# A change to a kernel

A Trainium2 kernel in raw Bass. Each change is traced through the code before it is run; then its result is given, and at the end why.

## The inputs

From the reference program:

~~~python
D_MODEL = 1024
BATCH = 1
SEQ = 256
DEPTH = 2
DEC_BATCH = 8
DEC_SEQ = 4
PAST_LEN = 256
PAGE_SIZE = 128
POOL_WIDTH = D_MODEL // 4
POOL_WINDOWS = (2, 4, 8, 16)
POOL_GROUPS = len(POOL_WINDOWS)
POOL_GROUP_WIDTH = POOL_WIDTH // POOL_GROUPS
POOL_BUF = max(POOL_WINDOWS) - 1
CONV_WIDTH = D_MODEL // 4
CONV_K = 31
CONV_BUF = CONV_K - 1
ATT_HEADS = 4
ATT_HEAD_DIM = D_MODEL // 8
ATT_WIDTH = ATT_HEADS * ATT_HEAD_DIM
ROT_DIM = ATT_HEAD_DIM // 4
ROPE_THETA = 500000.0
MOBA_BLOCK = 256
MOBA_TOPK = 3
MOBA_QUERY_ROWS = 128
MIX_WIDTH = POOL_WIDTH + CONV_WIDTH + ATT_WIDTH
IN_WIDTH = POOL_WIDTH + 2 * CONV_WIDTH + 3 * ATT_WIDTH
N_MEM = 256
MEM_HEADS = 4
MEM_HEAD_DIM = D_MODEL // MEM_HEADS
D_FF = ((8 * D_MODEL // 3 + 127) // 128) * 128
EPS = 1e-6
kernel_name = 'hybrid_pool_conv_moba_decoder_step'
~~~

The reference program's inputs, by name, type and shape:

~~~text
x_prompt: float32 [1, 256, 1024]
x_sample: float32 [8, 4, 1024]
cache_att_k: float32 [2, 20, 128, 4, 128]
cache_att_v: float32 [2, 20, 128, 4, 128]
cache_mem_k: float32 [2, 8, 256, 4, 256]
cache_mem_v: float32 [2, 8, 256, 4, 256]
state_pool: float32 [2, 8, 15, 256]
state_conv: float32 [2, 8, 30, 256]
page_table: int32 [8, 2]
mem_prompt: float32 [1, 256, 1024]
ln_ffn1: float32 [2, 1024]
w_ffn1_in: float32 [2, 1024, 5632]
w_ffn1_out: float32 [2, 2816, 1024]
ln_mix: float32 [2, 1024]
w_in: float32 [2, 1024, 2304]
pool_w: float32 [2, 4, 64, 64]
pool_scale: float32 [2, 256]
conv_dw_w: float32 [2, 31, 256]
conv_dw_b: float32 [2, 256]
conv_ln_g: float32 [2, 256]
conv_ln_b: float32 [2, 256]
conv_pw_w: float32 [2, 256, 256]
conv_pw_b: float32 [2, 256]
att_q_norm: float32 [2, 128]
att_k_norm: float32 [2, 128]
w_out: float32 [2, 1024, 1024]
ln_cross: float32 [2, 1024]
ln_mem: float32 [2, 1024]
w_cq: float32 [2, 1024, 1024]
w_ckv: float32 [2, 1024, 2048]
cq_norm: float32 [2, 256]
ck_norm: float32 [2, 256]
w_co: float32 [2, 1024, 1024]
ln_ffn2: float32 [2, 1024]
w_ffn2_in: float32 [2, 1024, 5632]
w_ffn2_out: float32 [2, 2816, 1024]
~~~

## The kernel

This version passes the check below. Parts that the changes do not touch are left out, as marked.

~~~python
from contextlib import ExitStack
import numpy as np
import concourse.bass as bass
from concourse import mybir
F32 = mybir.dt.float32
F32R = mybir.dt.float32r
I32 = mybir.dt.int32
ACT = mybir.ActivationFunctionType
ALU = mybir.AluOpType
AX = mybir.AxisListType
P = 128
D_MODEL, SEQ, DEPTH, SAMPLES, NEW, PAST, PAGE = 1024, 256, 2, 8, 4, 256, 128
TS = SAMPLES * NEW
T = SEQ + TS
KD = D_MODEL // P
D_FF = ((8 * D_MODEL // 3 + 127) // 128) * 128
KF = D_FF // P
POOL_W, CONV_W, HEADS, DH = 256, 256, 4, 128
ATT_W = HEADS * DH
WINDOWS = (2, 4, 8, 16)
PBUF, CONV_K = max(WINDOWS) - 1, 31
CBUF = CONV_K - 1
N_MEM, MDH = 256, 256
# ... lines 24 to 27 left out
PX = PBUF + SEQ + SAMPLES * (PBUF + NEW)
CX = CBUF + SEQ + SAMPLES * (CBUF + NEW)
ROWS = SAMPLES * HEADS * NEW
COLS = {}
_at = 0
for _name, _n in (("ident", P), ("causal", P), ("own", TS), ("pick", 2 * KD - 1), ("inv_win", 2), ("inv_first", 2 * max(WINDOWS)), ("cos", T), ("sin", T), ("swap", ROPE_DIM)):
    COLS[_name] = (_at, _at + _n)
    _at += _n
N_CONST = _at
PROWS = {}
_at = 0
for _name, _n in (("ln_ffn1", 8), ("ln_mix", 8), ("ln_cross", 8), ("ln_mem", 8), ("ln_ffn2", 8), ("pool_scale", 2),
                  ("conv_dw_b", 2), ("conv_ln_g", 2), ("conv_ln_b", 2), ("conv_pw_b", 2), ("att_q_norm", 1),
                  ("att_k_norm", 1), ("cq_norm", 2), ("conv_dw_w", 2 * CONV_K)):
    PROWS[_name] = (_at, _n)
    _at += _n
N_PROWS = _at
CX_ORDER = []
# ... lines 46 to 54 stand in the diff
for _name, _nu, _nt in (("f1in", KF, KF), ("f1out", 12, 4), ("win", 9, 0),
                        *((_n, 0, 1) for _n in MIX_ORDER), ("wout", 4, 4),
                        ("cq", 4, 4), ("ckv", 8, 0), *((_n, 0, 1) for _n in CX_ORDER), ("co", 4, 4), ("f2in", KF, KF),
                        ("f2out", 12, 4)):
    if _nu:
        UNITS[_name] = _u
    TURNS.setdefault(_name, []).extend(range(_t, _t + _nt))
    _u += _nu
# ... lines 63 to 69 left out
def shape_constants():
    c = np.zeros((P, N_CONST), np.float32)
    def put(name, a):
        c[:a.shape[0], COLS[name][0]:COLS[name][0] + a.shape[1]] = a
# ... lines 74 to 83 left out
    for g, win in enumerate(WINDOWS):
# ... lines 85 to 97 left out
def trunk_kernel(nc, a, o):
    with ExitStack() as ctx:
        cursor = [nc.sbuf_base + (-nc.sbuf_base) % 64]
        def at(name, shape, dt, offset):
            return nc.alloc_sbuf_tensor_at(name, [P, *shape], dt, offset=offset)
# ... lines 103 to 113 left out
        const = sb("shape_consts", [N_CONST])
# ... lines 115 to 120 left out
        q_diag = sb("q_diag", [2, SAMPLES * HEADS, 32])
        p_diag = sb("p_diag", [2, SAMPLES, 32])
        ones = sb("ones", [P])
        small = sb("small", [96])
        pages = nc.alloc_sbuf_tensor_at("pages", [1, SAMPLES * PAGES], I32, offset=region(SAMPLES * PAGES))
        h_at = region(2 * KD * T)
        h_hi = at("h_hi", [KD, T], F32R, h_at)
        h_lo = at("h_lo", [KD, T], F32R, h_at + 4 * KD * T)
        hh0, hl0 = h_at, h_at + 4 * KD * T
        squares = at("squares", [KD, T], F32, hl0)
# ... lines 131 to 137 stand in the diff
        cx_sprobs = at("cx_sample_probs", [N_MEM], F32, hh0)
        att_out_rows = at("att_out_rows", [ATT_W], F32, hh0)
        cx_out_rows = at("cx_out_rows", [2, 512], F32, hh0 + 4 * N_MEM)
        y_at = region(2 * KD * T)
        y_hi = at("y_hi", [KD, T], F32R, y_at)
# ... lines 143 to 148 stand in the diff
        gate_up = at("gate_up", [2, T], F32, mix_tmp_at)
        mix_tmp = at("mix_tmp", [2, T], F32, mix_tmp_at)
        norm_r = sb("norm_r", [T])
        kv_at = region(2 * 2048)
        mem_kv = at("mem_kv", [2, 2, D_MODEL], F32, kv_at)
        att_kv = at("att_kv", [2, PAGES, ATT_W], F32, kv_at)
        rows_in = at("rows_in", [2, 2, D_MODEL], F32, kv_at)
        conv_a = at("conv_a", [2, T], F32, kv_at + 8192)
        conv_gate = at("conv_gate", [2, T], F32, kv_at + 8192 + 8 * T)
        conv_acc = at("conv_acc", [2, T], F32, kv_at + 8192 + 16 * T)
# ... lines 159 to 163 left out
        att_kt = at("att_kt", [2, HEADS, PAST], F32, kt_at)
# ... lines 165 to 167 left out
        tap_products = at("tap_products", [TS, CONV_K], F32, kt_at + 8192)
# ... lines 169 to 182 left out
        v_t = az("v_t", [HEADS, T])
# ... lines 184 to 189 left out
        probs_t = az("att_probs_t", [HEADS, 384])
# ... lines 191 to 201 left out
        M = ctx.enter_context(nc.psum_tensor("fixed", [P, 4, 512], F32))
        SCORES, STAT, OUTS, NEWS = 0, 1, 2, 3
        def sem(name):
            return ctx.enter_context(nc.semaphore(name))
        raw_landed = [sem(f"raw_landed{i}") for i in range(2)]
        hi_ready, lo_ready, unit_used = sem("hi_ready"), sem("lo_ready"), sem("unit_used")
        acc_ready, acc_free = sem("acc_ready"), sem("acc_free")
# ... lines 209 to 215 left out
        gate_ready, zsq_ready, rq_ready, z_normed, z_done = (
            sem(n) for n in ("gate_ready", "zsq_ready", "rq_ready", "z_normed", "z_done"))
        mixer_idle, mixer_params, states_in = sem("mixer_idle"), sem("mixer_params"), sem("states_in")
        tiles_free, out_landed, carry_landed = sem("tiles_free"), sem("out_landed"), sem("carry_landed")
        pooled, fresh_ready = sem("pooled"), sem("fresh_ready")
        kv_landed = [sem(f"kv_landed{i}") for i in range(4)]
        conv_new_done = sem("conv_new_done")
# ... lines 223 to 228 left out
        q_diag_ready, news_done, s_bias, s_exp, s_probs, s_turned, s_probs_t = (
            sem(n) for n in ("q_diag_ready", "news_done", "s_bias", "s_exp", "s_probs", "s_turned", "s_probs_t"))
        p_bias, p_exp, p_probs = sem("p_bias"), sem("p_exp"), sem("p_probs")
        conv_done, ln_sum, ln_centred, ln_sq, ln_var, ln_root, ln_out, conv_silu = (
            sem(n) for n in ("conv_done", "ln_sum", "ln_centred", "ln_sq", "ln_var", "ln_root", "ln_out", "conv_silu"))
# ... lines 234 to 239 left out
        def cc(name, parts=P):
            return const[0:parts, COLS[name][0]:COLS[name][1]]
# ... lines 242 to 245 left out
        def ap(t, offset, dims, parts=P, part0=0):
            full = t[part0:part0 + parts]
            return bass.AP(tensor=full.tensor, offset=full.offset + offset, ap=[[full.ap[0][0], parts], *dims])
# ... lines 249 to 255 left out
        sm = lambda i, n=1: small[:, i:i + n]
# ... lines 257 to 266 left out
        def spread_p(dve):
            for c in range(2):
                dst = ap(p_diag, c * SAMPLES * 32, [[64, SAMPLES // 2], [48, 2], [1, HEADS * NEW]])
                ins = dve.tensor_copy(dst, M[:, SCORES, c * P:(c + 1) * P].rearrange("p (b o r) -> p b o r", b=SAMPLES // 2, o=2))
            return ins
        def normalise_probs(dve, L, exp_sem, exp_value, tile, parts, done):
            dve.wait_ge(exp_sem, exp_value)
            dve.reciprocal(sm(48, 8), sm(24, 8))
            dve.drain()
            for h in range(HEADS):
                for c, s in enumerate(parts):
                    dve.tensor_scalar(tile[:, h, s], tile[:, h, s], sm(48 + 2 * h + c), None, ALU.mult).then_inc(done, 1)
# ... lines 279 to 287 left out
        def passed(L, i, t):
            return turn_value(L, i, t) + 2
# ... lines 290 to 328 left out
        def _(sp):
            sp.dma_start(const[:, :], a["shape_constants"]).then_inc(const_landed, 16)
# ... lines 331 to 334 left out
            def load(L, i, u, src, nk=8, gates=False):
                sp.wait_ge(lo_ready, half_value(L, i, u, 1))
                sp.sem_inc(sp_passed, 1)
# ... lines 338 to 370 left out
            sp.dma_start(o["y_sample"].rearrange("b t d -> (b t) d"), y_rows[0:TS, 2, :]).then_inc(final_landed, 16)
            sp.wait_ge(final_landed, 32)
        @block.gpsimd
        def _(pool):
            pool.memset(ones[:, :], 1.0).then_inc(fills_done, 1)
            pool.memset(eps, EPS).then_inc(fills_done, 1)
            pool.memset(q_diag[:, :, :, :], 0.0).then_inc(fills_done, 1)
# ... lines 378 to 391 left out
            def pooling(c):
                def add(out, a, b):
# ... lines 394 to 421 left out
            with pool.Fori(0, DEPTH) as L:
# ... lines 423 to 433 left out
                pool.sem_inc(pool_passed, 1)
                for c in range(2):
                    pooling(c)
                pool.sem_inc(pooled, 1)
                for c in range(2):
                    windows = ap(cxt, c * CX + CBUF + SEQ, [[CBUF + NEW, SAMPLES], [1, NEW], [1, CONV_K]])
                    taps = ap(prm, PROWS["conv_dw_w"][0] + c, [[0, SAMPLES], [0, NEW], [2, CONV_K]])
                    products = ap(tap_products, 0, [[NEW * CONV_K, SAMPLES], [CONV_K, NEW], [1, CONV_K]])
                    pool.tensor_tensor(products, windows, taps, ALU.mult)
                    pool.drain()
                    left = CONV_K
                    while left > 1:
                        half = (left + 1) // 2
                        first = ap(tap_products, 0, [[CONV_K, TS], [1, left - half]])
                        pool.tensor_tensor(first, first, ap(tap_products, half, [[CONV_K, TS], [1, left - half]]), ALU.add)
                        pool.drain()
                        left = half
                    pool.tensor_scalar(conv_acc[:, c, SEQ:T], ap(tap_products, 0, [[CONV_K, TS]]), par("conv_dw_b", c), None, ALU.add)
                    pool.drain()
                pool.sem_inc(conv_new_done, 1)
                for b in range(2, SAMPLES):
                    numbers = page_numbers(pool, b)
                    if b < 4:
                        pool.wait_ge(score_done, L * (2 * SAMPLES) + SAMPLES)
                    else:
                        pool.wait_ge(v_used, L * (2 * SAMPLES) + b - 4 + 1)
                    pool.sem_inc(pool_passed, 1)
                    load_pages(pool, L, SAMPLES + b, numbers)
                pool.wait_ge(acc_free, passed(L, 0, TURNS["tok"][2]))
                for name, tile in (("att_k", k_tok), ("att_v", v_tok)):
                    pool.dma_start(o["p_" + name][L].rearrange("o (c p) h d -> p (o c) (h d)", p=P), tile[:, 0:2, :]).then_inc(out_landed, 16)
                    pool.dma_start(o["s_" + name][L].rearrange("b t h d -> (b t) (h d)"), tile[0:TS, 2, :]).then_inc(out_landed, 16)
                pool.dma_start(o["s_pool"][L][:, PBUF - NEW:PBUF, :], sstate[0:TS, 0:POOL_W]).then_inc(out_landed, 16)
                pool.dma_start(o["s_conv"][L][:, CBUF - NEW:CBUF, :], sstate[0:TS, POOL_W:]).then_inc(out_landed, 16)
                pool.dma_start(o["p_pool"][L, 0], pstate[0:PBUF, 0, :]).then_inc(out_landed, 16)
                pool.dma_start(o["p_conv"][L, 0], pstate[0:CBUF, 1, :]).then_inc(out_landed, 16)
                pool.wait_ge(out_landed, L * 160 + 128)
                pool.sem_inc(tiles_free, 1)
                pool.wait_ge(conv_silu, L + 1)
                for n in range(2 * SAMPLES):
# ... lines 474 to 476 left out
                    elif b < 2:
                        pool.wait_ge(acc_ready, passed(L, 0, TURNS["mem_k"][2 * (n - 2) + 1]))
# ... lines 479 to 482 left out
                    pool.sem_inc(pool_passed, 1)
# ... lines 484 to 487 left out
                pool.wait_ge(acc_free, passed(L, 0, TURNS["ckv"][7]))
# ... lines 489 to 491 left out
                pool.sem_inc(tiles_free, 1)
            pool.wait_ge(carry_landed, 32)
        @block.scalar
        def _(act):
            def copy(out, in_):
                return act.activation(out, in_, ACT.Copy)
            def split(L, i, u, base=0):
# ... lines 499 to 501 left out
                if kind == "turn":
                    act.wait_ge(acc_ready, passed(L, i, n_before))
# ... lines 504 to 509 left out
            def norm_in(L, n, m):
                if n == 0:
                    act.wait_ge(acc_free, passed(L, 0, -1))
                else:
                    act.wait_ge(acc_free, passed(L, 0, TURNS[("", "f1out", "wout", "co")[n]][m]))
                act.activation(x_squares[:, 2 * m:2 * m + 2, :], x[:, 2 * m:2 * m + 2, :], ACT.Square).then_inc(sq_ready, 1)
                for k in (2 * m, 2 * m + 1):
                    act.activation(h_hi[:, k, :], x[:, k, :], ACT.Copy, scale=par(NORMS[n], k)).then_inc(x_rounded, 1)
            def norm_root(L, n):
                act.wait_ge(stat_ready, L * 4 + n + 1)
                act.activation(norm_r[:, :], M[:, STAT, 0:T], ACT.Sqrt, bias=eps, scale=1.0 / D_MODEL).then_inc(root_ready, 1)
# ... lines 521 to 541 left out
            act.activation(sm(3, 2), sm(1, 2), ACT.Sqrt, bias=eps, scale=1.0 / D_MODEL).then_inc(mem_sq, 1)
            act.wait_ge(pages_landed, 16)
            act.wait_ge(start_taken, 10)
            with act.Fori(0, DEPTH) as L:
# ... lines 546 to 552 left out
                def key_half(L, t, n, out):
                    act.wait_ge(acc_ready, passed(L, 0, t))
                    copy(out, G[:, t % 2, 0, :]).then_inc(kt_half, 1)
                def att_keys(b):
                    t = TURNS["att_k"][b]
                    numbers = page_numbers(act, b + 2)
                    if b >= 2:
                        act.wait_ge(score_done, L * 16 + b - 1)
                        act.sem_inc(act_passed, 1)
                    act.wait_ge(acc_ready, passed(L, 0, t))
                    act.sem_inc(act_passed, 1)
# ... lines 564 to 566 left out
                    act.wait_ge(acc_free, passed(L, 0, t - 1))
                    act.sem_inc(acc_free, 1)
                for n in range(9):
                    split(L, 0, UNITS["win"] + n + 1)
                    if 1 <= n <= 4:
                        act.wait_ge(acc_free, passed(L, 0, TURNS["win"][n - 1]))
                        act.activation(qk_squares[:, 2 * n - 2:2 * n, :], z[:, 2 * n - 2:2 * n, :], ACT.Square).then_inc(zsq_ready, 1)
                    if n == 4:
                        t = TURNS["qk_stat"][0]
                        act.wait_ge(acc_ready, passed(L, 0, t))
                        act.activation(qk_rms[0:KD, :], G[0:KD, t % 2, 0, 0:T], ACT.Sqrt, bias=small[0:KD, 0:1], scale=1.0 / DH).then_inc(rq_ready, 1)
                    if n == 5:
                        act.wait_ge(gate_in, L + 1)
                        act.activation(conv_gate[:, :, :], conv_gate[:, :, :], ACT.Sigmoid).then_inc(gate_ready, 1)
# ... lines 581 to 595 stand in the diff
                    act.activation(y_hi[:, c, :], G[:, t % 2, c, 0:T], ACT.Copy, scale=par("pool_scale", c)).then_inc(y_rounded, 1)
                act.wait_ge(ln_var, L + 1)
                act.activation(norm_r[:, :], M[:, STAT, 0:T], ACT.Sqrt, bias=eps, scale=1.0 / CONV_W).then_inc(ln_root, 1)
                act.wait_ge(ln_out, L + 1)
                for c in range(2):
                    last = act.activation(conv_act[:, c, :], conv_acc[:, c, :], ACT.Silu, bias=par("conv_ln_b", c))
                last.then_inc(conv_silu, 1)
                t = TURNS["pw"][0]
                act.wait_ge(acc_ready, passed(L, 0, t))
                for c in range(2):
                    act.activation(y_hi[:, 2 + c, :], G[:, t % 2, c, 0:T], ACT.Identity, bias=par("conv_pw_b", c)).then_inc(y_rounded, 1)
# ... lines 607 to 612 left out
                for n in range(4):
                    split(L, 0, UNITS["cq"] + n + 1)
                    for k in (range(0, 2), range(2, 5), range(5, 8), ())[n]:
                        act.activation(y_hi[:, k, 0:N_MEM], mem_t[:, k, :], ACT.Copy, scale=par("ln_mem", k)).then_inc(m_rounded, 1)
                act.wait_ge(acc_ready, passed(L, 0, TURNS["cq"][3]))
                for j in range(4):
                    act.wait_ge(acc_free, passed(L, 0, TURNS["cq"][j]))
                    act.activation(squares[:, 2 * j:2 * j + 2, :], z[:, 2 * j:2 * j + 2, :], ACT.Square).then_inc(zsq_ready, 1)
                for n in range(4):
                    t = TURNS["ckv"][n]
                    split(L, 0, UNITS["ckv"] + n + 1)
                    for c in range(2):
                        act.wait_ge(acc_ready, passed(L, 0, t))
                        act.activation(G[:, t % 2, c, 256:512], G[:, t % 2, c, 0:MDH], ACT.Square,
                                       accum_out=sm(32 + 4 * c + n)).then_inc(mk_sq, 1)
                    if n == 0:
                        t = TURNS["cq_stat"][0]
                        act.wait_ge(acc_ready, passed(L, 0, t))
                        act.activation(cq_rms[0:KD, :], G[0:KD, t % 2, 0, 0:T], ACT.Sqrt, bias=small[0:KD, 0:1], scale=1.0 / MDH).then_inc(rq_ready, 1)
# ... lines 632 to 637 left out
                act.activation(sm(40, 8), sm(32, 8), ACT.Sqrt, bias=eps, scale=1.0 / MDH).then_inc(mk_root, 1)
                split(L, 0, UNITS["ckv"] + 5)
                act.wait_ge(s_bias, L * 2 + 2)
                act.activation(cx_sprobs[:, :], M[:, SCORES, 0:N_MEM], ACT.Exp, bias=sm(5), scale=MDH ** -0.5, accum_out=sm(6)).then_inc(s_exp, 1)
                split(L, 0, UNITS["ckv"] + 6)
                split(L, 0, UNITS["ckv"] + 7)
                for j in range(2):
                    t = TURNS["cx_s"][j]
                    act.wait_ge(cx_bias, L * 2 + j + 1)
                    for e in range(2):
                        h = 2 * j + e
                        for c in range(2):
                            act.activation(cx_probs[:, h, 256 * c:256 * c + 256], G[:, t % 2, e, 256 * c:256 * c + 256], ACT.Exp,
                                           bias=sm(16 + 2 * h + c), scale=MDH ** -0.5, accum_out=sm(24 + 2 * h + c)).then_inc(p_exp, 1)
# ... lines 652 to 660 left out
        def _(dve):
            def tt(out, in0, in1, op):
                return dve.tensor_tensor(out, in0, in1, op)
# ... lines 664 to 686 left out
            def norm_in(L, n, m):
                for k in (2 * m, 2 * m + 1):
                    dve.wait_ge(x_rounded, L * 32 + 8 * n + k + 1)
                    stt(h_lo[:, k, :], x[:, k, :], par(NORMS[n], k), h_hi[:, k, :].bitcast(F32), ALU.mult, ALU.subtract).then_inc(h_ready, 1)
# ... lines 691 to 694 left out
            def scaled(out, in_):
                return tt(out, in_, ap(norm_r, 0, [[0, 2], [1, T]]), ALU.mult)
            def free(ins):
                return ins.then_inc(acc_free, 1)
            def acc(L, t, i=0):
                dve.wait_ge(acc_ready, passed(L, i, t))
                return G[:, t % 2, :, :]
# ... lines 702 to 704 left out
            def ffn(L, which, fin, fout):
                u0, t0 = UNITS[fin], TURNS[fin][0]
                with dve.Fori(0, KF // 2) as i:
                    for j in range(2):
# ... lines 709 to 711 left out
                        scaled(gate_up[:, :, :], pair[:, :, 0:T]).then_inc(gate_scaled, 1)
                        free(dve.drain())
# ... lines 714 to 721 left out
                        tt(lo, gate_up[:, 1, :], hi.bitcast(F32), ALU.subtract).then_inc(g_ready, 1)
# ... lines 723 to 731 left out
            dve.sem_inc(acc_free, 2)
            dve.sem_inc(lo_ready, 4)
            dve.sem_inc(mixer_idle, 1)
# ... lines 735 to 737 left out
            for c in range(2):
                dve.tensor_scalar(rows_in[:, 0, c, :], rows_in[:, 0, c, :], sm(3 + c), None, ALU.mult).then_inc(mem_norm, 1)
# ... lines 740 to 752 left out
            with dve.Fori(0, DEPTH) as L:
# ... lines 754 to 772 left out
                def taps(j0, j1):
                    for j in range(j0, j1):
                        w = PROWS["conv_dw_w"][0] + 2 * j
                        for c in range(2):
                            out, src = conv_acc[:, c, 0:SEQ], cxt[:, c, j:j + SEQ]
                            if j == 0:
                                dve.tensor_scalar(out, src, prm[:, w + c:w + c + 1], par("conv_dw_b", c), ALU.mult, ALU.add)
                            else:
                                stt(out, src, prm[:, w + c:w + c + 1], out, ALU.mult, ALU.add)
                        dve.drain()
                def win(n, j0=0, j1=0):
                    split(L, 0, UNITS["win"] + n + 1)
                    dve.drain()
                    taps(j0, j1)
                    if n in (7, 8):
                        dve.wait_ge(acc_free, passed(L, 0, TURNS["win"][n] - 1))
                    return acc(L, TURNS["win"][n])
# ... lines 790 to 794 left out
                dve.reciprocal(qk_rms[0:KD, :], qk_rms[0:KD, :]).then_inc(r_ready, 1)
                free(dve.drain())
                free(scaled(conv_gate[:, :, :], win(5)[:, :, 0:T]))
                dve.drain()
                dve.sem_inc(gate_in, 1)
# ... lines 800 to 806 left out
                for j in range(4):
                    pair = acc(L, TURNS["qk_root"][j])
                    stt(z[:, 2 * j:2 * j + 2, :], z[:, 2 * j:2 * j + 2, :], par("att_q_norm" if j < 2 else "att_k_norm"), pair[:, :, 0:T],
                        ALU.mult, ALU.mult).then_inc(z_normed, 1)
                    free(dve.drain())
                pair = win(6, 0, 4)
                tt(pxt[:, :, PBUF:PBUF + SEQ], pair[:, :, 0:SEQ], ap(norm_r, 0, [[0, 2], [1, SEQ]]), ALU.mult)
                free(tt(fresh[:, 0:2, :], pair[:, :, SEQ:T], ap(norm_r, SEQ, [[0, 2], [1, TS]]), ALU.mult))
# ... lines 815 to 818 left out
                dve.sem_inc(pool_in, 1)
                for j in range(4):
                    pair = acc(L, TURNS["rope"][j])
                    turned = z[0:ROPE_DIM, 2 * j:2 * j + 2, :]
                    cos2 = ap(const, COLS["cos"][0], [[0, 2], [1, T]], ROPE_DIM)
                    sin2 = ap(const, COLS["sin"][0], [[0, 2], [1, T]], ROPE_DIM)
                    free(tt(rope_tmp[0:ROPE_DIM, :, :], pair[0:ROPE_DIM, :, 0:T], sin2, ALU.mult))
                    tt(turned, turned, cos2, ALU.mult)
                    dve.drain()
# ... lines 828 to 869 stand in the diff
                    last = stt(y_lo[:, c, :], pair[:, c, 0:T], par("pool_scale", c), y_hi[:, c, :].bitcast(F32), ALU.mult, ALU.subtract
                               ).then_inc(y_ready, 1)
                free(dve.drain())
                pair = acc(L, TURNS["state_out"][0])
# ... lines 874 to 890 stand in the diff
                for c in range(2):
                    last = stt(conv_acc[:, c, :], conv_acc[:, c, :], par("conv_ln_g", c), norm_r[:, :], ALU.mult, ALU.mult)
                last.then_inc(ln_out, 1)
                for j in range(2):
                    pair = acc(L, TURNS["att_o"][j])
                    s = slice(4 + 2 * j, 6 + 2 * j)
                    dve.tensor_copy(y_hi[:, s, 0:SEQ], pair[:, :, 0:SEQ])
                    dve.drain()
                    free(tt(y_lo[:, s, 0:SEQ], pair[:, :, 0:SEQ], y_hi[:, s, 0:SEQ].bitcast(F32), ALU.subtract))
                pair = acc(L, TURNS["pw"][0])
                dve.wait_ge(y_rounded, L * 4 + 4)
                for c in range(2):
                    stt(y_lo[:, 2 + c, :], pair[:, c, 0:T], par("conv_pw_b", c), y_hi[:, 2 + c, :].bitcast(F32), ALU.add, ALU.subtract
                        ).then_inc(y_ready, 1)
                free(dve.drain())
                dve.wait_ge(v_used, L * 16 + 8)
                dve.tensor_copy(att_out_rows[:, :], M[:, OUTS, :]).then_inc(s_rows_out, 1)
                acc(L, TURNS["att_so"][0])
                new = bass.AP(tensor=G, offset=(TURNS["att_so"][0] % 2) * 1024, ap=[[2048, P], [P + NEW, HEADS], [HEADS * NEW, SAMPLES], [1, NEW]])
# ... lines 910 to 912 left out
                tt(lo, new, hi.bitcast(F32), ALU.subtract).then_inc(y_ready, 1)
                free(dve.drain())
# ... lines 915 to 938 left out
                for n in range(4):
                    split(L, 0, UNITS["ckv"] + n + 1)
                    ckv_out(n)
                    if n == 0:
                        dve.wait_ge(rq_ready, L * 2 + 2)
                        acc(L, TURNS["cq_stat"][0])
                        dve.reciprocal(cq_rms[0:KD, :], cq_rms[0:KD, :]).then_inc(r_ready, 1)
                        free(dve.drain())
                    for b in (2 * n, 2 * n + 1):
                        if b == 1:
# ... lines 949 to 956 left out
                            dve.sem_inc(z_done, 1)
# ... lines 958 to 968 left out
                for c in range(2):
                    for h in range(HEADS):
                        s = slice(h * MDH, (h + 1) * MDH)
                        stt(mk[:, c, s], mk[:, c, s], sm(56 + 4 * c + h), ck_gain[:, :], ALU.mult, ALU.mult).then_inc(mk_ready, 1)
# ... lines 973 to 976 left out
                dve.tensor_scalar(sm(5), sm(64), MDH ** -0.5, None, ALU.mult).then_inc(s_bias, 1)
                dve.wait_ge(s_exp, L * 2 + 2)
                dve.reciprocal(sm(7), sm(6))
                dve.drain()
                dve.tensor_scalar(cx_sprobs[:, :], cx_sprobs[:, :], sm(7), None, ALU.mult).then_inc(s_probs, 1)
# ... lines 982 to 987 left out
                dve.wait_ge(s_turned, L * 2 + 2)
                spread_p(dve).then_inc(s_probs_t, 1)
                split(L, 0, UNITS["ckv"] + 7)
                ckv_out(6)
                for j in range(2):
# ... lines 993 to 996 left out
                    dve.tensor_scalar(sm(16 + 4 * j, 4), sm(72 + 4 * j, 4), MDH ** -0.5, None, ALU.mult).then_inc(cx_bias, 1)
                for j in range(2):
                    dve.wait_ge(p_exp, L * 16 + 8 + 4 * j + 4)
                    free(dve.reciprocal(sm(48 + 4 * j, 4), sm(24 + 4 * j, 4)))
                dve.drain()
                for h in range(HEADS):
                    for c in range(2):
                        s = slice(256 * c, 256 * c + 256)
                        dve.tensor_scalar(cx_probs[:, h, s], cx_probs[:, h, s], sm(48 + 2 * h + c), None, ALU.mult).then_inc(p_probs, 1)
# ... lines 1006 to 1018 left out
                dve.tensor_copy(cx_out_rows[:, :, :], M[:, OUTS:OUTS + 2, :]).then_inc(s_rows_out, 1)
# ... lines 1020 to 1031 left out
                free(dve.drain())
# ... lines 1033 to 1038 left out
                dve.sem_inc(mixer_idle, 1)
# ... lines 1040 to 1048 left out
        def _(pe):
            def mm(out, lhsT, rhs, start=True, stop=True, **kw):
                return pe.matmul(out, lhsT, rhs, start=start, stop=stop, **kw)
            def take(L, t, i=0):
                pe.wait_ge(acc_free, turn_value(L, i, t))
                return G[:, t % 2, :, :]
            def unit(L, i, u, pair, rhs, first=True, last=True, nk=8, k0=0, tokens=T, wait=None):
# ... lines 1056 to 1067 left out
                return ins.then_inc(acc_ready if last else unit_used, 1)
# ... lines 1069 to 1090 left out
            def turn(out, in_, n=P):
                return pe.transpose(out, in_, ident[0:n, 0:n])
            pe.sem_inc(acc_ready, 2)
# ... lines 1094 to 1114 left out
            with pe.Fori(0, DEPTH) as L:
# ... lines 1116 to 1123 left out
                ins.then_inc(acc_ready, 1)
                def win(n):
                    pair = take(L, TURNS["win"][n])
                    unit(L, 0, UNITS["win"] + n, pair, h, wait=h_wait(L, 1))
                def rows32(b):
                    return slice(32 * (b // 2), 32 * (b // 2) + 32)
# ... lines 1130 to 1135 left out
                def att_keys(b):
# ... lines 1137 to 1142 left out
                    ins.then_inc(acc_ready, 1)
# ... lines 1144 to 1147 left out
                for n in range(5):
                    win(n)
                pair = take(L, TURNS["qk_stat"][0])
                for k in range(KD):
                    if k % 2 == 0:
                        pe.wait_ge(zsq_ready, L * 8 + k // 2 + 1)
                    ins = mm(pair[0:KD, 0, 0:T], into_row(k), qk_squares[:, k, :], k == 0, k == KD - 1)
                ins.then_inc(acc_ready, 1)
                win(5)
                pe.wait_ge(r_ready, L * 2 + 1)
                for j in range(4):
                    pair = take(L, TURNS["qk_root"][j])
                    for e in range(2):
                        ins = mm(pair[:, e, 0:T], from_row(2 * j + e), qk_rms[0:KD, :])
                    ins.then_inc(acc_ready, 1)
                win(6)
                for j in range(4):
                    pair = take(L, TURNS["rope"][j])
                    pe.wait_ge(z_normed, L * 4 + j + 1)
# ... lines 1167 to 1172 stand in the diff
                att_keys(2)
                att_keys(3)
                win(8)
# ... lines 1176 to 1186 stand in the diff
                    n = P if c < 2 else TS
                    for hd in range(HEADS):
# ... lines 1189 to 1206 stand in the diff
                for c in range(2):
                    d = pool_diff(c)
                    mm(pair[:, c, 0:SEQ], pool_w[:, c, :], d[:, PBUF:PBUF + SEQ])
                    new = d[:, PBUF + SEQ:].rearrange("p (b r) -> p b r", b=SAMPLES)[:, :, PBUF:]
                    ins = mm(pair[:, c, SEQ:T].rearrange("p (b t) -> p b t", b=SAMPLES), pool_w[:, c, :], new)
                ins.then_inc(acc_ready, 1)
                pair = take(L, TURNS["state_out"][0])
                pe.wait_ge(fresh_ready, L + 1)
                for k in range(4):
                    turn(pair[0:TS, 0, k * P:(k + 1) * P], fresh[:, k, :])
                for c in range(2):
# ... lines 1218 to 1240 stand in the diff
                    n = SAMPLES + b
                    tile = att_v2 if b % 4 >= 2 else att_kv
                    pe.wait_ge(kv_sem(False, n), kv_value(L, False, n))
                    for c in range(PAGES):
                        ins = mm(M[rows32(b), OUTS, :], p_diag[:, c, b, :], tile[:, b % 2, c, :], False, b % 2 == 1 and c == PAGES - 1,
                                 skip_group_check=True)
# ... lines 1247 to 1252 stand in the diff
                    for e in range(2):
                        hd = 2 * j + e
                        s = slice(hd * P, (hd + 1) * P)
                        mm(pair[:, e, 0:P], v_tok[:, 0, s], probs_t[:, hd, 0:P])
                        mm(pair[:, e, P:SEQ], v_tok[:, 0, s], probs_t[:, hd, P:SEQ], True, False)
                        ins = mm(pair[:, e, P:SEQ], v_tok[:, 1, s], probs_t[:, hd, SEQ:384], False, True)
                    ins.then_inc(acc_ready, 1)
                pair = take(L, TURNS["pw"][0])
                pe.wait_ge(conv_silu, L + 1)
                for m in range(2):
                    for k in range(2):
                        ins = mm(pair[:, m, 0:T], pw_w[:, k, m * P:(m + 1) * P], conv_act[:, k, :], k == 0, k == 1)
                ins.then_inc(acc_ready, 1)
                for b in range(4, SAMPLES):
                    att_values(b)
                pair = take(L, TURNS["att_so"][0])
                pe.wait_ge(s_rows_out, L * 2 + 1)
                for hd in range(HEADS):
                    ins = turn(pair[:, 0, hd * P:(hd + 1) * P], att_out_rows[:, hd * P:(hd + 1) * P])
                ins.then_inc(acc_ready, 1)
# ... lines 1273 to 1282 left out
                def ckv(n):
                    u = UNITS["ckv"] + n
                    pair = take(L, TURNS["ckv"][n])
                    for k in range(KD):
# ... lines 1287 to 1289 left out
                        for c in range(2):
                            tok = slice(c * P, (c + 1) * P)
# ... lines 1292 to 1295 left out
                    ins.then_inc(acc_ready, 1)
                def mem_keys(b):
                    pe.wait_ge(kv_sem(True, b), kv_value(L, True, b))
                    for half in range(2):
                        pair = take(L, TURNS["mem_k"][2 * b + half])
                        for q in range(4):
                            for c in range(2):
                                hd = 4 * half + q
                                col = 256 * (q % 2) + P * c
                                ins = turn(pair[:, q // 2, col:col + P], mem_kv[:, b % 2, c, hd * P:(hd + 1) * P])
                        ins.then_inc(acc_ready, 1)
                def mem_scores(b):
                    pe.wait_ge(acc_free, passed(L, 0, TURNS["mem_k"][2 * b + 1]))
# ... lines 1309 to 1322 left out
                for n in range(4):
                    ckv(n)
                    if n == 0:
# ... lines 1326 to 1330 left out
                        ins.then_inc(acc_ready, 1)
                    for b in (2 * n, 2 * n + 1):
                        if b == 1:
                            pe.wait_ge(r_ready, L * 2 + 2)
                            for j in range(2):
# ... lines 1336 to 1338 left out
                                ins.then_inc(acc_ready, 1)
# ... lines 1340 to 1348 left out
                for j in range(2):
                    pair = take(L, TURNS["mkt"][j])
                    for q in range(4):
                        for c in range(2):
                            hd = 4 * j + q
                            col = 256 * (q % 2) + P * c
                            ins = turn(pair[:, q // 2, col:col + P], mk[:, c, hd * P:(hd + 1) * P])
                    ins.then_inc(acc_ready, 1)
                pe.wait_ge(s_probs, L * 2 + 2)
                for c in range(2):
                    ins = turn(M[:, SCORES, c * P:(c + 1) * P], cx_sprobs[:, c * P:(c + 1) * P])
                ins.then_inc(s_turned, 1)
                ckv(6)
                pe.wait_ge(z_done, L * 5 + 5)
                pe.wait_ge(acc_free, passed(L, 0, TURNS["mkt"][1]))
                for j in range(2):
                    pair = take(L, TURNS["cx_s"][j])
                    for e in range(2):
                        for c in range(2):
                            for d in range(2):
                                hd = 2 * (2 * j + e) + d
                                ins = mm(pair[:, e, 256 * c:256 * c + 256], z[:, hd, c * P:(c + 1) * P], mkt[:, hd, :], d == 0, d == 1)
                    ins.then_inc(acc_ready, 1)
                pe.wait_ge(s_probs_t, L * 2 + 2)
# ... lines 1373 to 1377 left out
                for j in range(2):
                    pair = take(L, TURNS["cx_pt"][j])
                    pe.wait_ge(p_probs, L * 16 + 8 + 4 * j + 4)
# ... lines 1381 to 1385 left out
                    ins.then_inc(acc_ready, 1)
                for j in range(2):
                    pair = take(L, TURNS["cx_o"][j])
                    pe.wait_ge(acc_free, passed(L, 0, TURNS["cx_pt"][j]))
# ... lines 1390 to 1395 left out
                    ins.then_inc(acc_ready, 1)
# ... lines 1397 to 1402 left out
                ins.then_inc(acc_ready, 1)
                pe.wait_ge(y_ready, L * 6 + 6)
                pe.wait_ge(acc_free, passed(L, 0, TURNS["cx_o"][1]))
# ... lines 1406 to 1409 left out
            pe.wait_ge(acc_free, N_TURNS * DEPTH + 2)
# ... lines 1411 to 1433 left out
    ins = {key[3:]: nc.dram_tensor(key, a.shape, _mybir.dt.from_np(a.dtype), kind="ExternalInput").ap() for key, a in arrays.items()}
# ... lines 1435 to 1438 left out
~~~

## The check

Each version is built for the chip and then run in the instruction-level simulator with its race detector on. The run must end, and the outputs must be finite and agree with the reference within bounds. A version can fail by a data race, a semaphore race, a deadlock, NaN or inf, wrong values, a read of memory that it has not written, or a refusal by the build. The simulator fills memory that was never written with NaN and refuses most reads of bytes that still belong to an earlier tile.

## Change 1, to the kernel above

~~~diff
--- before.py
+++ after.py
@@ -46,9 +46,9 @@
 for _n in range(4):
     CX_ORDER += ["ckv"] + (["cq_stat"] + ["mem_k"] * 2 + ["cq_root"] * 2 + ["mem_k"] * 2 if _n == 0 else ["mem_k"] * 4)
 CX_ORDER += ["ckv", "ckv", "mkt", "mkt", "ckv", "cx_s", "cx_s", "ckv", "cx_pt", "cx_pt", "cx_o", "cx_o", "cx_so"]
-MIX_ORDER = (["state_in"] + ["win"] * 5 + ["qk_stat", "win"] + ["qk_root"] * 4 + ["win"] + ["rope"] * 4 + ["att_k"] * 2
-             + ["win"] + ["att_k"] * 2 + ["win"] + ["att_k"] * 4 + ["tok"] * 3 + ["att_s"] * 2 + ["pool", "state_out"]
-             + ["att_pt"] * 2 + ["att_o"] * 2 + ["pw", "att_so"])
+MIX_ORDER = (["state_in"] + ["win"] * 5 + ["qk_stat", "win"] + ["qk_root"] * 4 + ["win"] + ["rope"] * 4 + ["att_s"] * 2 + ["att_k"] * 2
+             + ["win"] + ["att_k"] * 2 + ["win"] + ["att_k"] * 4 + ["att_pt"] * 2 + ["tok"] * 3 + ["pool", "state_out"]
+             + ["att_o"] * 2 + ["pw", "att_so"])
 WIN_COLUMNS = (3, 4, 5, 6, 1, 2, 0, 7, 8)
 UNITS, TURNS = {}, {}
 _u = _t = 0
@@ -131,7 +131,6 @@
         cq_rms = at("cq_rms", [T], F32, hh0)
         conv_sq = at("conv_sq", [2, T], F32, hh0 + 16 * T)
         conv_act = at("conv_act", [2, T], F32, hh0 + 24 * T)
-        probs = at("att_probs", [HEADS, 384], F32, hl0)
         sprobs = at("att_sample_probs", [PAST + TS], F32, hl0 + 6144)
         new_probs_t = at("att_new_probs_t", [ROWS], F32, hl0 + 6144 + 4 * (PAST + TS))
         cx_probs = at("cx_probs", [HEADS, 512], F32, hl0)
@@ -143,6 +142,7 @@
         y_lo = at("y_lo", [KD, T], F32R, y_at + 4 * KD * T)
         norm_tmp = at("norm_tmp", [KD, T], F32, y_at + 4 * KD * T)
         qk_squares = at("qk_squares", [KD, T], F32, y_at)
+        probs = at("att_probs", [HEADS, 384], F32, y_at)
         qk_rms = at("qk_rms", [T], F32, y_at + 4 * KD * T)
         rope_tmp = at("rope_tmp", [2, T], F32, y_at + 4 * KD * T + 4 * T)
         mix_tmp_at = region(2 * T)
@@ -581,15 +581,16 @@
                     if n >= 6:
                         for b in ((0, 1), (2, 3), (4, 5, 6, 7))[n - 6]:
                             att_keys(b)
+                    if n == 6:
+                        for h in range(HEADS):
+                            act.wait_ge(p_bias, L * 2 + 1)
+                            for c, s in ((0, slice(0, 128)), (1, slice(128, 384))):
+                                act.activation(probs[:, h, s], probs[:, h, s], ACT.Exp, bias=sm(16 + 2 * h + c), scale=DH ** -0.5,
+                                               accum_out=sm(24 + 2 * h + c)).then_inc(p_exp, 1)
+                act.wait_ge(s_bias, L * 2 + 1)
+                act.activation(sprobs[:, :], sprobs[:, :], ACT.Exp, bias=sm(5), scale=DH ** -0.5, accum_out=sm(6)).then_inc(s_exp, 1)
                 act.wait_ge(ln_centred, L + 1)
                 act.activation(conv_sq[:, :, :], conv_acc[:, :, :], ACT.Square).then_inc(ln_sq, 1)
-                for h in range(HEADS):
-                    act.wait_ge(p_bias, L * 2 + 1)
-                    for c, s in ((0, slice(0, 128)), (1, slice(128, 384))):
-                        act.activation(probs[:, h, s], probs[:, h, s], ACT.Exp, bias=sm(16 + 2 * h + c), scale=DH ** -0.5,
-                                       accum_out=sm(24 + 2 * h + c)).then_inc(p_exp, 1)
-                act.wait_ge(s_bias, L * 2 + 1)
-                act.activation(sprobs[:, :], sprobs[:, :], ACT.Exp, bias=sm(5), scale=DH ** -0.5, accum_out=sm(6)).then_inc(s_exp, 1)
                 t = TURNS["pool"][0]
                 act.wait_ge(acc_ready, passed(L, 0, t))
                 for c in range(2):
@@ -828,42 +829,54 @@
                     tt(turned, turned, rope_tmp[0:ROPE_DIM, :, :], ALU.add).then_inc(z_done, 1)
                     dve.drain()
                 spread_q(dve, att=True)
+                for j in range(2):
+                    pair = acc(L, TURNS["att_s"][j])
+                    blocks = pair.rearrange("p e (n c) -> p e n c", n=2)[:, :, :, 0:P]
+                    causal4 = ap(const, COLS["causal"][0], [[0, 2], [0, 2], [1, P]])
+                    out = ap(probs, 2 * j * 384, [[384, 2], [256, 2], [1, P]])
+                    tt(out, blocks, causal4, ALU.add)
+                    free(dve.tensor_copy(probs[:, 2 * j:2 * j + 2, P:2 * P], pair[:, :, P:2 * P]))
+                dve.drain()
+                peak = small[:, 72:80].rearrange("p (h c) -> p h c", c=2)
+                dve.tensor_reduce(peak[:, :, 0], probs[:, :, 0:P], AX.X, ALU.max, negate=True)
+                dve.tensor_reduce(peak[:, :, 1], probs[:, :, P:384], AX.X, ALU.max, negate=True)
+                dve.drain()
+                dve.tensor_scalar(sm(16, 8), sm(72, 8), DH ** -0.5, None, ALU.mult).then_inc(p_bias, 2)
                 free(scaled(v_t[:, 0:2, :], win(7, 4, 8)[:, :, 0:T]))
-                free(scaled(v_t[:, 2:4, :], win(8, 8, 12)[:, :, 0:T]))
-                taps(12, CONV_K)
-                dve.sem_inc(conv_done, 1)
+                normalise_probs(dve, L, p_exp, L * 16 + 8, probs, (slice(0, P), slice(P, 384)), p_probs)
+                free(scaled(v_t[:, 2:4, :], win(8, 8, 11)[:, :, 0:T]))
+                taps(11, 24)
+                dve.wait_ge(news_done, L + 1)
+                dve.tensor_copy(sprobs[:, 0:PAST], M[:, SCORES, 0:PAST])
+                tt(sprobs[:, PAST:], M[:, NEWS, 0:TS], cc("own"), ALU.add)
+                dve.drain()
+                dve.tensor_reduce(sm(64), sprobs[:, :], AX.X, ALU.max, negate=True)
+                dve.drain()
+                dve.tensor_scalar(sm(5), sm(64), DH ** -0.5, None, ALU.mult).then_inc(s_bias, 1)
                 dve.wait_ge(acc_free, passed(L, 0, TURNS["att_k"][SAMPLES - 1]))
                 dve.sem_inc(dve_passed, 1)
+                for j in range(2):
+                    pair = acc(L, TURNS["att_pt"][j])
+                    free(dve.tensor_copy(probs_t[:, 2 * j:2 * j + 2, :], pair[:, :, 0:384]))
                 for c in range(3):
                     n = P if c < 2 else TS
                     pair = acc(L, TURNS["tok"][c])
                     dve.tensor_copy(k_tok[0:n, c, :], pair[0:n, 0, :])
                     last = dve.tensor_copy(v_tok[0:n, c, :], pair[0:n, 1, :])
                     free(last)
+                taps(24, CONV_K)
+                dve.sem_inc(conv_done, 1)
+                dve.wait_ge(s_exp, L * 2 + 1)
+                dve.reciprocal(sm(7), sm(6))
+                dve.drain()
+                dve.tensor_scalar(sprobs[:, :], sprobs[:, :], sm(7), None, ALU.mult).then_inc(s_probs, 1)
                 dve.wait_ge(ln_sum, L + 1)
                 for c in range(2):
                     last = stt(conv_acc[:, c, :], M[:, STAT, 0:T], -1.0 / CONV_W, conv_acc[:, c, :], ALU.mult, ALU.add)
                 last.then_inc(ln_centred, 1)
-                for j in range(2):
-                    pair = acc(L, TURNS["att_s"][j])
-                    blocks = pair.rearrange("p e (n c) -> p e n c", n=2)[:, :, :, 0:P]
-                    causal4 = ap(const, COLS["causal"][0], [[0, 2], [0, 2], [1, P]])
-                    out = ap(probs, 2 * j * 384, [[384, 2], [256, 2], [1, P]])
-                    tt(out, blocks, causal4, ALU.add)
-                    free(dve.tensor_copy(probs[:, 2 * j:2 * j + 2, P:2 * P], pair[:, :, P:2 * P]))
-                dve.drain()
-                peak = small[:, 72:80].rearrange("p (h c) -> p h c", c=2)
-                dve.tensor_reduce(peak[:, :, 0], probs[:, :, 0:P], AX.X, ALU.max, negate=True)
-                dve.tensor_reduce(peak[:, :, 1], probs[:, :, P:384], AX.X, ALU.max, negate=True)
-                dve.drain()
-                dve.tensor_scalar(sm(16, 8), sm(72, 8), DH ** -0.5, None, ALU.mult).then_inc(p_bias, 2)
-                dve.wait_ge(news_done, L + 1)
-                dve.tensor_copy(sprobs[:, 0:PAST], M[:, SCORES, 0:PAST])
-                tt(sprobs[:, PAST:], M[:, NEWS, 0:TS], cc("own"), ALU.add)
-                dve.drain()
-                dve.tensor_reduce(sm(64), sprobs[:, :], AX.X, ALU.max, negate=True)
-                dve.drain()
-                dve.tensor_scalar(sm(5), sm(64), DH ** -0.5, None, ALU.mult).then_inc(s_bias, 1)
+                dve.wait_ge(s_turned, L * 2 + 1)
+                spread_p(dve)
+                dve.tensor_copy(new_probs_t[0:TS, :], M[0:TS, SCORES, PAST:PAST + ROWS]).then_inc(s_probs_t, 1)
                 pair = acc(L, TURNS["pool"][0])
                 dve.wait_ge(y_rounded, L * 4 + 2)
                 for c in range(2):
@@ -874,17 +887,6 @@
                 dve.tensor_copy(sstate[0:TS, :], pair[0:TS, 0, :])
                 dve.tensor_copy(pstate[0:PBUF, 0, :], pair[0:PBUF, 1, 0:256])
                 free(dve.tensor_copy(pstate[0:CBUF, 1, :], pair[0:CBUF, 1, 256:512]))
-                normalise_probs(dve, L, p_exp, L * 16 + 8, probs, (slice(0, P), slice(P, 384)), p_probs)
-                dve.wait_ge(s_exp, L * 2 + 1)
-                dve.reciprocal(sm(7), sm(6))
-                dve.drain()
-                dve.tensor_scalar(sprobs[:, :], sprobs[:, :], sm(7), None, ALU.mult).then_inc(s_probs, 1)
-                for j in range(2):
-                    pair = acc(L, TURNS["att_pt"][j])
-                    free(dve.tensor_copy(probs_t[:, 2 * j:2 * j + 2, :], pair[:, :, 0:384]))
-                dve.wait_ge(s_turned, L * 2 + 1)
-                spread_p(dve)
-                dve.tensor_copy(new_probs_t[0:TS, :], M[0:TS, SCORES, PAST:PAST + ROWS]).then_inc(s_probs_t, 1)
                 dve.wait_ge(ln_root, L + 1)
                 dve.reciprocal(norm_r[:, :], norm_r[:, :])
                 dve.drain()
@@ -1167,6 +1169,14 @@
                     for e in range(2):
                         ins = mm(pair[0:ROPE_DIM, e, 0:T], cc("swap"), z[:, 2 * j + e, :])
                     ins.then_inc(acc_ready, 1)
+                pe.wait_ge(z_done, L * 5 + 4)
+                for j in range(2):
+                    pair = take(L, TURNS["att_s"][j])
+                    for e in range(2):
+                        hd = 2 * j + e
+                        mm(pair[:, e, 0:P], z[:, hd, 0:P], z[:, HEADS + hd, 0:P])
+                        ins = mm(pair[:, e, P:384], z[:, hd, P:SEQ], z[:, HEADS + hd, 0:SEQ])
+                    ins.then_inc(acc_ready, 1)
                 att_keys(0)
                 att_keys(1)
                 win(7)
@@ -1176,11 +1186,20 @@
                 for b in range(4, SAMPLES):
                     att_keys(b)
                 att_scores(SAMPLES - 1)
-                pe.wait_ge(conv_done, L + 1)
-                pe.wait_ge(conv_new_done, L + 1)
-                for c in range(2):
-                    ins = mm(M[:, STAT, 0:T], ones[:, :], conv_acc[:, c, :], c == 0, c == 1)
-                ins.then_inc(ln_sum, 1)
+                for b in range(SAMPLES):
+                    for hd in range(HEADS):
+                        ins = mm(M[rows32(b), NEWS, 0:TS], q_diag[:, 0, b * HEADS + hd, :], z[:, HEADS + hd, SEQ:T],
+                                 b % 2 == 0 and hd == 0, b % 2 == 1 and hd == HEADS - 1, skip_group_check=True)
+                ins.then_inc(news_done, 1)
+                for j in range(2):
+                    pair = take(L, TURNS["att_pt"][j])
+                    pe.wait_ge(p_probs, L * 16 + 4 * j + 4)
+                    for e in range(2):
+                        hd = 2 * j + e
+                        turn(pair[:, e, 0:P], probs[:, hd, 0:P])
+                        turn(pair[:, e, P:2 * P], probs[:, hd, P:2 * P])
+                        ins = turn(pair[:, e, 2 * P:3 * P], probs[:, hd, 2 * P:3 * P])
+                    ins.then_inc(acc_ready, 1)
                 pe.wait_ge(z_done, L * 5 + 4)
                 for c in range(3):
                     pair = take(L, TURNS["tok"][c])
@@ -1189,18 +1208,15 @@
                         turn(pair[0:n, 0, hd * P:(hd + 1) * P], z[:, HEADS + hd, c * P:c * P + n])
                         ins = turn(pair[0:n, 1, hd * P:(hd + 1) * P], v_t[:, hd, c * P:c * P + n])
                     ins.then_inc(acc_ready, 1)
-                for b in range(SAMPLES):
-                    for hd in range(HEADS):
-                        ins = mm(M[rows32(b), NEWS, 0:TS], q_diag[:, 0, b * HEADS + hd, :], z[:, HEADS + hd, SEQ:T],
-                                 b % 2 == 0 and hd == 0, b % 2 == 1 and hd == HEADS - 1, skip_group_check=True)
-                ins.then_inc(news_done, 1)
-                for j in range(2):
-                    pair = take(L, TURNS["att_s"][j])
-                    for e in range(2):
-                        hd = 2 * j + e
-                        mm(pair[:, e, 0:P], z[:, hd, 0:P], z[:, HEADS + hd, 0:P])
-                        ins = mm(pair[:, e, P:384], z[:, hd, P:SEQ], z[:, HEADS + hd, 0:SEQ])
-                    ins.then_inc(acc_ready, 1)
+                pe.wait_ge(conv_done, L + 1)
+                pe.wait_ge(conv_new_done, L + 1)
+                for c in range(2):
+                    ins = mm(M[:, STAT, 0:T], ones[:, :], conv_acc[:, c, :], c == 0, c == 1)
+                ins.then_inc(ln_sum, 1)
+                pe.wait_ge(s_probs, L * 2 + 1)
+                for c in range(2):
+                    turn(M[:, SCORES, c * P:(c + 1) * P], sprobs[:, c * P:(c + 1) * P])
+                turn(M[0:TS, SCORES, 2 * P:3 * P], sprobs[:, 2 * P:]).then_inc(s_turned, 1)
                 pair = take(L, TURNS["pool"][0])
                 pe.wait_ge(pooled, L + 1)
                 pe.wait_ge(mixer_params, L * 96 + 96)
@@ -1218,23 +1234,6 @@
                     turn(pair[0:PBUF, 1, c * P:(c + 1) * P], pxt[:, c, SEQ:SEQ + PBUF])
                     ins = turn(pair[0:CBUF, 1, 256 + c * P:256 + (c + 1) * P], cxt[:, c, SEQ:SEQ + CBUF])
                 ins.then_inc(acc_ready, 1)
-                pe.wait_ge(ln_sq, L + 1)
-                for c in range(2):
-                    ins = mm(M[:, STAT, 0:T], ones[:, :], conv_sq[:, c, :], c == 0, c == 1)
-                ins.then_inc(ln_var, 1)
-                for j in range(2):
-                    pair = take(L, TURNS["att_pt"][j])
-                    pe.wait_ge(p_probs, L * 16 + 4 * j + 4)
-                    for e in range(2):
-                        hd = 2 * j + e
-                        turn(pair[:, e, 0:P], probs[:, hd, 0:P])
-                        turn(pair[:, e, P:2 * P], probs[:, hd, P:2 * P])
-                        ins = turn(pair[:, e, 2 * P:3 * P], probs[:, hd, 2 * P:3 * P])
-                    ins.then_inc(acc_ready, 1)
-                pe.wait_ge(s_probs, L * 2 + 1)
-                for c in range(2):
-                    turn(M[:, SCORES, c * P:(c + 1) * P], sprobs[:, c * P:(c + 1) * P])
-                turn(M[0:TS, SCORES, 2 * P:3 * P], sprobs[:, 2 * P:]).then_inc(s_turned, 1)
                 pe.wait_ge(s_probs_t, L * 2 + 1)
                 mm(M[:, OUTS, :], new_probs_t[0:TS, :], v_tok[0:TS, 2, :], True, False, skip_group_check=True)
                 def att_values(b):
@@ -1247,6 +1246,10 @@
                     ins.then_inc(v_used, 1)
                 for b in range(4):
                     att_values(b)
+                pe.wait_ge(ln_sq, L + 1)
+                for c in range(2):
+                    ins = mm(M[:, STAT, 0:T], ones[:, :], conv_sq[:, c, :], c == 0, c == 1)
+                ins.then_inc(ln_var, 1)
                 for j in range(2):
                     pair = take(L, TURNS["att_o"][j])
                     pe.wait_ge(acc_free, passed(L, 0, TURNS["att_pt"][j]))
~~~

### Trace

1. The hunks in order.
- MIX_ORDER: `att_s` moves to just after `rope`, and `att_pt` to just after the last `att_k`, before `tok`. Turn numbers and G halves (t % 2) change.
- `probs` moves from `hl0` (h_lo) to `y_at`: 4·384·4 = 6144 bytes per partition, over `y_hi` and `qk_squares`.
- ScalarE: the probs Exp runs at n == 6, and the sprobs Exp before `ln_sq`.
- VectorE: score copy and `p_bias` follow `spread_q`; `normalise_probs` sits between win(7) and win(8); sprobs, `s_bias` and the `att_pt` copies come before `tok`; taps split 11/24/31; `s_probs` and `s_probs_t` now precede pool and state_out.
- The old VectorE block after state_out is removed.
- TensorE: `att_s` after rope; NEWS, `att_pt`, tok, STAT sum and sprobs turns in a new order; `ln_var` after att_values(0..3).

2. Turn order. TensorE takes rope×4, att_s×2, att_k 0-1, win7, att_k 2-3, win8, att_k 4-7, att_pt×2, tok×3, pool, state_out, att_o×2, pw, att_so. That is MIX_ORDER entry for entry. The list has the same number of entries, so the per-layer count is unchanged. `att_so` computes its offset from `TURNS["att_so"][0] % 2`, so a parity shift is followed.

3. Increments of `acc_free`. VectorE and ScalarE both raise it. ScalarE's att_keys(0) has `act.wait_ge(acc_free, passed(L, 0, t - 1))`, where t − 1 is now att_s[1], freed by VectorE's `free(dve.tensor_copy(probs...` . VectorE's win(7) and win(8) wait for `TURNS["win"][n] - 1`, i.e. att_k 1 and 3. Before freeing att_pt, VectorE waits `passed(L, 0, TURNS["att_k"][SAMPLES - 1])`. Each handover between the engines is closed by a wait.

4. Is there a cycle around the early Exp? ScalarE at n = 6 waits `p_bias >= L*2+1`; VectorE posts 2 before win(7), having needed only rope and att_s. VectorE's win(7) then needs ScalarE's split at n = 7, which follows the Exp. VectorE's `normalise_probs` waits p_exp L·16 + 8, given at n = 6. Win7 is freed before that wait, so att_k 3 can be taken, and win(8) follows. `news_done` needs the ScalarE-side att_k frees only. No cycle shows.

5. The later chain. VectorE posts `s_bias`, ScalarE runs the sprobs Exp before waiting on `ln_centred`, and VectorE's `s_exp` wait is met. VectorE posts `conv_done` and `s_probs`; TensorE gives `ln_sum` then `s_turned`; VectorE then posts `ln_centred` and `s_probs_t`. TensorE's pool turn needs tok[1] freed, state_out needs tok[2]; both are freed earlier. `ln_var` waits on `ln_sq`, which needs only `ln_centred`. No hang here.

6. The bytes of `probs` in `y_at`. 6144 bytes cover rows 0 to 5 of `qk_squares` (1152 bytes each). TensorE reads qk_squares in qk_stat, before att_s, and VectorE's `acc(L, TURNS["att_s"][j])` waits for a later completion. The first `y_hi` write, in ScalarE's pool step, waits `acc_ready` for pool, after the probs transposes in TensorE order, and the Trainium skill (the TensorE page) says matmuls complete in program order. `qk_rms` and `rope_tmp` begin 9216 bytes on. Aliases in left-out lines are not visible.

7. `sprobs` is still inside h_lo (hl0+6144). Its first write follows `dve.wait_ge(news_done, L + 1)`, and NEWS follows win(8) on TensorE, so the reads of h_lo are over. `p_diag` and `new_probs_t` follow `s_turned`, later still.

8. PSUM. VectorE reads SCORES and NEWS after `news_done`; TensorE next writes SCORES after `s_probs`, which VectorE posts later. STAT is rewritten only after `ln_sq`, itself after VectorE's read. No bank meets two engines.

9. Which orderings went with the removed VectorE block? `s_probs_t` used to be posted after the state_out copies; it is now posted before `acc(L, TURNS["pool"][0])`. What relied on that? `s_probs_t` gates TensorE's att_values, which raise `v_used`, and GpSimd waits on `v_used` for pages b = 4..7, last value L·16 + 4.

10. GpSimd's code after those loads: `pool.wait_ge(acc_free, passed(L, 0, TURNS["tok"][2]))`, then the k/v stores, then `pool.dma_start(o["s_pool"][L]..., sstate[0:TS, 0:POOL_W])`, and likewise `s_conv`, `p_pool`, `p_conv` from `sstate` and `pstate`. The writers are VectorE's `dve.tensor_copy(sstate[0:TS, :], pair[0:TS, 0, :])` and the two `pstate` copies, in state_out, two turns after tok[2]. The explicit wait does not cover them.

11. Before the change: state_out copies, then s_probs_t on VectorE, then TensorE's att_values(0..3), then v_used = 4, then GpSimd's stores. The b = 7 wait thus covered the copies. Is there a substitute now? For L = 0: VectorE posts `s_probs_t` = 1, then waits for pool and ScalarE's `y_rounded` before copying state_out. TensorE does pool, state_out, then waits only on `s_probs_t` and page semaphores before raising v_used 1..4; its state_out `take` needs only tok[2] freed, and nothing there waits for state_out's own free. `ln_sq` comes after att_values and needs only `ln_centred`, also before the copies. So v_used = 4 and tok[2] freed can both hold with `sstate` not yet copied.

12. Other GpSimd waits in between: `score_done` is earlier still. `load_pages` is not printed in full, but its printed callers wait on page reuse, and nothing printed there concerns state_out. So the stores read `sstate` and `pstate` unordered with VectorE's writes. If the stores came first, they would read bytes that these copies have not yet written; page loads on GpSimd probably delay them, so stale data is schedule dependent while the missing order is not.

13. Weighing. Turn order, aliases, banks and waits otherwise hold. One fault stands: the output DMAs of `sstate`/`pstate` lost the order once carried by `s_probs_t` through `v_used`. The race detector should report the SBUF access pair in the first layer. A read ahead of the copies or wrong values are only possible on some schedules and rank below. The forecast is a data race.

Verdict before the run: it fails with a data race (chance of passing: 8 in 100).

### Result

The version failed with a data race.

~~~text
RaceCondition: Single-core race (core 0)
READ(sample_state_116) without proper synchronization with prior op WRITE(sample_state_116) which is DVE instruction #355, but this READ is only synchronized with DVE instructions through #352. The current op is SDMA packets on SWDGE queue 0 (qPoolDynamic) engines 5,6,7,8,9,10,11,12 (#44 on engine 0).
Prior Instruction I-3191 : DVE TensorCopy wait:S[acc_ready]>=R[DVE_tmp_3188] out=[dt.float32@sample_state_116_set:[[512, 32], [1, 512]]] in=[dt.float32@pairs_set+1024:[[2048, 32], [1, 512]]] 
Current Instruction I-1074 :  PL DMACopy out=[dt.float32@out_s_pool_set:R[Pool_tmp_1072][[3840, 8], [256, 4], [1, 256]], R64[Pool_bcreg1_lo:Pool_bcreg1_hi]] in=[dt.float32@sample_state_116_set:[[512, 32], [1, 1], [1, 256]], R64[Pool_bcreg1_lo:Pool_bcreg1_hi]] queue=qPoolDynamic mode=Copy oob_is_err=True cce_op=AluOpType.bypass single_packet=False ant_dge_precooked=False  update:S[out_landed]+=16
~~~

## Trying a fix

Steps 10 to 12 found it: DVE #355 writes `sample_state_116` (`sstate`), and the `s_pool` DMA is synchronized only through #352. Waiting for the `state_out` turn instead of `tok[2]` orders both states' stores and keeps the early `s_probs_t`.

~~~diff
--- before.py
+++ after.py
@@ -460,5 +460,5 @@
                     pool.sem_inc(pool_passed, 1)
                     load_pages(pool, L, SAMPLES + b, numbers)
-                pool.wait_ge(acc_free, passed(L, 0, TURNS["tok"][2]))
+                pool.wait_ge(acc_free, passed(L, 0, TURNS["state_out"][0]))
                 for name, tile in (("att_k", k_tok), ("att_v", v_tok)):
                     pool.dma_start(o["p_" + name][L].rearrange("o (c p) h d -> p (o c) (h d)", p=P), tile[:, 0:2, :]).then_inc(out_landed, 16)
~~~

VectorE frees `state_out` on the last `pstate` copy, after the `sstate` copy, and that turn follows `tok[2]`, so one wait covers every store below. The printed work leading to that free needs nothing GpSimd does after its page loads, so no cycle appears. Later increments of `acc_free` follow the counted ones. The remaining risk is a second fault behind the first, in left-out lines or in aliases. Chance of passing: 86 in 100.

The patched version passed the check.

The pass confirms that the new wait orders the `sstate` and `pstate` stores behind their copies, in simulation; the patched version was not run on a chip. It cures the fault. The k and v stores need only tok[2] but now also wait for VectorE's `state_out` copies. TensorE's part of pool and `state_out` was already ahead of them through the `v_used` wait of b = 7, so their possible overlap with ScalarE's and VectorE's part of those turns is given up; the kernel before change 1 did not allow it either. The reordering of change 1 stays whole, and the printed code shows no other place to mend.

## Why change 1 failed

The deciding rule comes from the Trainium skill's overview: engines run in parallel and synchronize only through semaphores. Before the change, VectorE posted `s_probs_t` after the state copies, and TensorE raised `v_used` only after that post. GpSimd's wait for b = 7 therefore protected the stores, although no wait there named `state_out`. A chip could store old bytes (not run).

The trace in hindsight. The forecast was right. Steps 9 to 11 decided it: the moved `s_probs_t`, the `v_used` wait of b = 7, and a tok[2] wait two turns short.

Step 4 is false in "`news_done` needs the ScalarE-side att_k frees only". att_k 5 comes two turns after win(8), so its `take` also needs VectorE's free of win(8); that free precedes the `news_done` wait on VectorE, so no cycle follows.

Step 6 is false in "`qk_rms` and `rope_tmp` begin 9216 bytes on". `rope_tmp` begins 9216 + 1152 = 10368 bytes on, so the overlap verdict stands.

Steps 6 and 12 leaned on left-out lines, as they said. The result confirms the `sstate` pair but names no layer. The patched version's pass settles the remaining cycle and alias doubts in simulation.

To carry over. When a semaphore post moves ahead of work on its engine, follow every wait downstream of it, even through another engine. Check that each use of that work's results by another engine or a DMA is still ordered after it, by a wait of its own or through another chain of waits.
